# A change to a kernel

A Trainium2 kernel in raw Bass. Each change is traced through the code before it is run; then its result is given, and at the end why.

## The inputs

From the reference program:

~~~python
D_MODEL = 1024
BATCH = 1
SEQ = 256
DEPTH = 2
GRID_W = 64
CTX_LEN = 256
MLA_HEADS = 8
QK_NOPE = 64
QK_ROPE = 32
V_HEAD = 64
Q_LORA = 384
KV_LORA = 256
CONV_CH = 256
CONV_WIDTH = 31
SC_CH = 256
SC_WIDTH = 3
N_BRANCH = 3
D_FF = int(math.ceil(8 * D_MODEL / 3 / 256)) * 256
N_MOD = 6
ROPE_THETA = 10000.0
EPS = 1e-6
Q_BLOCK = 128
Q_A_END = Q_LORA
KV_A_END = Q_A_END + KV_LORA + QK_ROPE
GLU_END = KV_A_END + 2 * CONV_CH
SC_END = GLU_END + 3 * SC_CH
GATE_END = SC_END + N_BRANCH * D_MODEL
IN_COLS = GATE_END
kernel_name = 'hybrid_mla_conformer_shortconv_dit'
_drawn_inputs = setup_inputs
def setup_inputs(seed: int = 0) -> dict:
    key = jax.random.key(seed)
    ks = iter(jax.random.split(key, 32))
    def nrm(shape, scale):
        return jax.random.normal(next(ks), shape, jnp.float32) * scale
    def gain(shape):
        return 1.0 + nrm(shape, 0.02)
    return {
        'x': nrm((BATCH, SEQ, D_MODEL), 1.0),
        'c': nrm((BATCH, D_MODEL), 1.0),
        'ctx': nrm((BATCH, CTX_LEN, D_MODEL), 1.0),
        'c_ctx': nrm((D_MODEL,), 1.0),
        'w_mod': nrm((DEPTH, D_MODEL, N_MOD * D_MODEL), 0.5 * D_MODEL ** -0.5),
        'b_mod': nrm((DEPTH, N_MOD * D_MODEL), 0.01),
        'ln1_g': gain((DEPTH, D_MODEL)),
        'w_in': nrm((DEPTH, D_MODEL, IN_COLS), D_MODEL ** -0.5),
        'q_a_norm_g': gain((DEPTH, Q_LORA)),
        'w_q_b': nrm((DEPTH, Q_LORA, MLA_HEADS * (QK_NOPE + QK_ROPE)), Q_LORA ** -0.5),
        'kv_a_norm_g': gain((DEPTH, KV_LORA)),
        'w_kv_b': nrm((DEPTH, KV_LORA, MLA_HEADS * (QK_NOPE + V_HEAD)), KV_LORA ** -0.5),
        'w_mla_o': nrm((DEPTH, MLA_HEADS * V_HEAD, D_MODEL), (MLA_HEADS * V_HEAD) ** -0.5),
        'conv_dw': nrm((DEPTH, CONV_WIDTH, CONV_CH), CONV_WIDTH ** -0.5),
        'conv_dw_b': nrm((DEPTH, CONV_CH), 0.01),
        'conv_ln_g': gain((DEPTH, CONV_CH)),
        'conv_ln_b': nrm((DEPTH, CONV_CH), 0.01),
        'w_conv_o': nrm((DEPTH, CONV_CH, D_MODEL), CONV_CH ** -0.5),
        'sc_dw': nrm((DEPTH, SC_WIDTH, SC_CH), SC_WIDTH ** -0.5),
        'w_sc_o': nrm((DEPTH, SC_CH, D_MODEL), SC_CH ** -0.5),
        'w_o': nrm((DEPTH, D_MODEL, D_MODEL), D_MODEL ** -0.5),
        'ln2_g': gain((DEPTH, D_MODEL)),
        'w_ff1': nrm((DEPTH, D_MODEL, D_FF), D_MODEL ** -0.5),
        'w_ff3': nrm((DEPTH, D_MODEL, D_FF), D_MODEL ** -0.5),
        'w_ff2': nrm((DEPTH, D_FF, D_MODEL), D_FF ** -0.5),
        'final_g': gain((D_MODEL,)),
    }
def setup_inputs(seed=0):
    import zlib
    import numpy as np
    out = dict(_drawn_inputs(seed))
    spreads = {}
    factors = {'ctx': 4.631,
     'b_mod': 3.288,
     'ln1_g': 5.147,
     'q_a_norm_g': 27.337,
     'w_q_b': 2.718,
     'kv_a_norm_g': 26.359,
     'conv_dw_b': 64.0,
     'conv_ln_g': 200.0,
     'conv_ln_b': 200.0,
     'ln2_g': 21.222,
     'final_g': 23.082}
    for name, (base, spread) in spreads.items():
        noise = np.random.default_rng([zlib.crc32(name.encode()), seed]).standard_normal(out[name].shape)
        drawn = base * np.exp(spread * noise) if base else spread * noise
        out[name] = __import__('jax').numpy.asarray(drawn.astype(out[name].dtype))
    for name, factor in factors.items():
        out[name] = (out[name] * factor).astype(out[name].dtype)
    return out
~~~

## The kernel

This version passes the check below. Parts that the changes do not touch are left out, as marked.

~~~python
import math
from contextlib import ExitStack, contextmanager
import concourse.bass as bass
from concourse import mybir
D = 1024
SEQ = 256
DEPTH = 2
HEADS, NOPE, ROPE, VH = 8, 64, 32, 64
QL, KVL = 384, 256
CH = 256
TAPS, SC_TAPS = 31, 3
FF = 2816
GRID_W = 64
EPS = 1e-6
P = 128
DT = D // P
T = 2 * SEQ
# ... lines 18 to 21 left out
GATE0 = SC0 + 3 * CH
SCALE = (NOPE + ROPE) ** -0.5
CW = P
SLOTS = 4
SLOT = DT * CW
NMOD = 6
# ... lines 28 to 34 stand in the diff
ROWS = SCW + 2 * SC_TAPS
N_VEC = 9 + 1
FING, CVEC = 0, 8
# ... lines 38 to 42 left out
FF_GROUPS = [8, 8, 6]
HEAD_KINDS = ["keys", "queries", "values"]
AHEAD = 3
# ... lines 46 to 55 left out
class Tally:
    def __init__(self):
        self.n, self.var, self.step = 0, None, 0
    def now(self):
        return self.n if self.var is None else self.var * self.step + self.n
    def next(self):
        self.n += 1
        return self.now()
@contextmanager
def turns(eng, times, steps):
    before = [(t, t.n, k) for t, k in steps]
    with eng.Fori(0, times) as i:
        for t, _, k in before:
# ... lines 69 to 72 left out
        t.n, t.var, t.step = n + k * times, None, 0
class Tile:
    def __init__(self, bank, done, before, drained):
        self.bank, self.done, self.before, self.drained = bank, done, before, drained
class Place:
    def __init__(self):
        self.chunk, self.tiles, self.operand, self.unit, self.duo, self.square, self.added, self.heads, self.gates, self.mod = (Tally() for _ in range(10))
        self.turn = self.layers = 0
        self.uses = [Tally() for _ in range(4)]
        self.ring = 0
        self.z = 0
        self.split_by_slot = False
    def tile(self):
        b = self.ring % 4
        self.ring += 1
        before = self.uses[b].now()
        return Tile(b, self.tiles.next(), before, self.uses[b].next())
    @contextmanager
    def loop(self, eng, times, chunks=0, tiles=0, operands=0, units=0, duos=0, squares=0, heads=0, gates=0, mods=0, extra=()):
        self.ring = 0
        steps = [(self.chunk, chunks), (self.tiles, tiles), (self.operand, operands),
                 (self.unit, units), (self.duo, duos), (self.square, squares), (self.heads, heads), (self.gates, gates), (self.mod, mods), *extra]
        steps += [(u, (tiles - b + 3) // 4 if tiles > b else 0) for b, u in enumerate(self.uses)]
        assert times > 1 and chunks % SLOTS == 0
        with turns(eng, times, steps) as i:
            yield i
        self.ring = 0
def build(nc, x, c, ctx_in, c_ctx, w_mod, b_mod, ln1_g, w_in, q_a_norm_g, w_q_b, kv_a_norm_g,
# ... lines 101 to 105 left out
    with stack:
        def sb(name, shape, dt=F32):
            return stack.enter_context(nc.sbuf_tensor(name, shape, dt))
        def sem(name):
            return stack.enter_context(nc.semaphore(name))
# ... lines 111 to 116 left out
        G = sb("G", [P, DT, T])
        Uhi = sb("Uhi", [P, 9, T], F32R)
        Ulo = sb("Ulo", [P, 9, T], F32R)
        QT, CT0, AT0, CO0, SO0 = 0, 3, 5, 0, 2
        ATT = sb("ATT", [P, 7 * T])
# ... lines 122 to 125 left out
        PR = sb("PR", [P, 2, T])
        KR = PR[NOPE:NOPE + ROPE, 0, :]
        PAD = TAPS // 2
        U = sb("U", [P, 2, 2, SEQ + 2 * PAD])
        ACC = sb("ACC", [P, 2, T])
        C = sb("C", [P, 2, 2, SEQ + 2])
        BG = sb("BG", [P, 2, T])
        V = sb("V", [P, 4, HEADS * VH])
        SQ, TG = V[:, 0:2, :], V[:, 2:4, :]
        SUM = sb("SUM", [P, T])
        ROOT = sb("ROOT", [P, T])
        RSTD = sb("RSTD", [P, T])
        Z = sb("Z", [P, 2, T])
# ... lines 139 to 144 stand in the diff
        CTH = sb("CTH", [P, 16])
        CS = sb("CS", [P, 2, DT])
        CV = sb("CV", [P, DT, 32])
        WARM = sb("WARM", [P, 8])
        NM = sb("NM", [P, 2])
# ... lines 150 to 167 stand in the diff
        PT = stack.enter_context(nc.psum_tensor("probsT", [P, T], F32))
        PV = stack.enter_context(nc.psum_tensor("attended", [P, T], F32))
# ... lines 170 to 176 left out
        slot_free = sem("slot_free")
        hi_done = sem("hi_done")
        lo_done = [sem(f"lo_done{b}") for b in range(SLOTS)]
        mod_in = [sem(f"mod_in{b}") for b in range(MSLOTS)]
        first_in = [[sem(f"first_in{p}{e}") for e in range(2)] for p in range(PARTS)]
# ... lines 182 to 187 stand in the diff
        tile_done = sem("tile_done")
        drained = [sem(f"drained{b}") for b in range(4)]
# ... lines 190 to 206 left out
        pool_step = sem("pool_step")
# ... lines 208 to 213 left out
        cond_done = sem("cond_done")
# ... lines 215 to 218 left out
        def parts(kind, slot):
# ... lines 220 to 222 left out
            if kind == "keys":
                raw = Wraw[:, slot, 0:4 * P].rearrange("p (k h e d) -> p k h e d", k=2, h=2, e=2)
# ... lines 225 to 230 left out
            src = Wraw[:, slot, 0:groups * raw_w].rearrange("p (g n) -> p g n", g=groups)
            dst = [w[:, slot, 0:groups * packed_w].rearrange("p (g n) -> p g n", g=groups) for w in (Whi, Wlo)]
# ... lines 233 to 261 left out
        NS = [2, 1]
        half = [slice(s * SEQ, (s + 1) * SEQ) for s in range(2)]
# ... lines 264 to 270 left out
        def _(sp):
# ... lines 272 to 275 left out
            def load(w, row0, k, col, width):
                slot, n = at.chunk.n % SLOTS, at.chunk.n
                if at.chunk.var is not None:
                    sp.wait_ge(lo_done[slot], at.chunk.var * (at.chunk.step // SLOTS) + n // SLOTS)
                    sp.sem_inc(slot_free, 1)
                elif n >= SLOTS:
                    sp.wait_ge(lo_done[slot], n // SLOTS)
                sp.dma_start(Wraw[:, slot, 0:k * width].rearrange("p (k n) -> p k n", k=k),
                             w[row0:row0 + k * P, bass.ds(col, width)].rearrange(
                                 "(k p) n -> p k n", p=P)).then_inc(raw_in[slot], 16)
# ... lines 286 to 300 stand in the diff
                load(w_in[l], 0, DT, cols[n], ROPE if cols[n] == ROPE0 else CW)
            sp.dma_start(G[:, 0:4, :].rearrange("p (t h) n -> p t (h n)", t=2),
                         x[0].rearrange("(t p) d -> p t d", p=P)).then_inc(x_in, 16)
            sp.dma_start(G[:, 4:8, :].rearrange("p (t h) n -> p t (h n)", t=2),
# ... lines 305 to 318 left out
            for part in range(PARTS):
                if part == 2:
                    sp.wait_ge(sq_done, DT)
# ... lines 322 to 329 left out
            for l in range(DEPTH):
                wi = w_in[l]
# ... lines 332 to 364 left out
                    gate(PAIRS - 1, j)
                for j in range(4):
# ... lines 367 to 399 stand in the diff
                            down(i)
                    g0 += n
            for h in range(2):
                for j in range(2):
                    sp.wait_ge(out_ready, 2 * h + j + 1)
                    sp.dma_start(out[0, j * P:(j + 1) * P, h * T:(h + 1) * T],
                                 X[:, 2 * h + j, :]).then_inc(stored, 16)
            sp.wait_ge(stored, 64)
        @block.gpsimd
        def _(pool):
            at = Place()
            step = Tally()
            def mark(ins):
                ins.then_inc(pool_step, 1)
                return step.next()
# ... lines 415 to 423 stand in the diff
                v = mark(pool.memset(SUM[:, :], 0.0))
                pool.wait_ge(pool_step, v)
            def add_square(n):
# ... lines 427 to 430 left out
                pool.tensor_tensor(SUM[:, 0:n], SUM[:, 0:n], SQ[:, slot, 0:n], ALU.add).then_inc(sq_summed, 1)
                at.square.next()
                at.added.next()
            def look(kind="plain"):
                split_lo(pool, 0, at, kind)
# ... lines 436 to 442 left out
            pool.memset(U[:, :, :, :].rearrange("p a b c -> p (a b c)"), 0.0).then_inc(padded, 1)
# ... lines 444 to 502 left out
        def _(act):
            at = Place()
            def look(kind="plain"):
                split_hi(act, at, kind)
            def copy_out(dst, n=T, func=ACT.Copy, scale=1.0, m=P):
                t = at.tile()
                act.wait_ge(tile_done, t.done)
                act.activation(dst, banks[t.bank][0:m, 0:n], func, scale=scale).then_inc(drained[t.bank], 1)
                return t
            def square(src, n, i, count):
# ... lines 513 to 517 left out
                act.activation(SQ[:, slot, 0:n], src, ACT.Square).then_inc(sq_done, 1)
                at.square.next()
            def root(n, width):
                t = at.tile()
                act.wait_ge(tile_done, t.done)
                act.activation(ROOT[:, 0:n], banks[t.bank][:, 0:n], ACT.Sqrt, bias=EPS,
                               scale=1.0 / width).then_inc(root_done, 1)
            warmed = iter(range(8))
            def load_sqrt():
                w = next(warmed)
# ... lines 528 to 535 stand in the diff
                    act.wait_ge(mod_cols, at.turn)
                act.activation(ROW[:, 0:n], S[0][:, 0:n], ACT.Copy).then_inc(mod_rows, 1)
                at.turn += 1
            def operand(dst, src, z=True, scale=1.0):
# ... lines 540 to 542 left out
                act.activation(dst, src, ACT.Copy, scale=scale).then_inc(op_hi, 1)
# ... lines 544 to 571 left out
            for l in range(DEPTH):
# ... lines 573 to 705 left out
                outs = []
                def group(first_done=None):
                    before = outs[-2:]
                    for j in range(2):
                        look(next(nxt))
                        if before:
                            act.wait_ge(drained[before[j].bank], before[j].drained)
                        copy_out(TG[:, j, 0:TQ], TQ, ACT.Tanh, 0.5)
                        if j == 0 and first_done:
                            first_done()
                    for j in range(2):
                        look(next(nxt))
                        outs.append(at.tile())
# ... lines 719 to 739 left out
                act.wait_ge(tile_done, at.tiles.now() - 2)
                for k in range(DT):
                    t = outs[DT + k]
                    act.wait_ge(drained[t.bank], t.drained)
                    operand(Hhi[:, k, 0:TQ], G[:, k, 0:TQ], z=False, scale=0.5)
                def residual_squares(m):
# ... lines 746 to 757 stand in the diff
                for g, n in enumerate(FF_GROUPS):
                    last = g == len(FF_GROUPS) - 1
                    with at.loop(act, n // 2, chunks=4, tiles=4, operands=2) as i:
                        for j in range(2):
                            look()
                            t = at.tile()
                            act.wait_ge(tile_done, t.done)
                            act.activation(TG[:, j, 0:TQ], banks[t.bank][:, 0:TQ], ACT.Tanh,
                                           scale=0.5).then_inc(gate_tanh, 1)
                        for j in range(2):
                            look()
                            t = at.tile()
                            act.wait_ge(drained[t.bank], t.drained)
# ... lines 771 to 778 stand in the diff
                        for j in range(8):
                            if j < DT - AHEAD:
                                look()
                            residual_squares(j)
                    else:
                        if last:
                            at.ring = 0
                            for j in range(8):
                                if j == 6:
# ... lines 788 to 793 stand in the diff
                                for j in range(4):
                                    look()
                                    at.tile()
                root(SEQ if l == DEPTH - 1 else T, D)
            act.wait_ge(fin_z, DT)
            for h in range(2):
                for j in range(2):
                    t = at.tile()
                    act.wait_ge(tile_done, t.done)
                    act.activation(X[:, 2 * h + j, :], banks[t.bank][:, :], ACT.Copy).then_inc(out_ready, 1)
        @block.vector
        def _(dve):
            at = Place()
            step = Tally()
            add, mult, sub = ALU.add, ALU.mult, ALU.subtract
            def mark(ins):
                ins.then_inc(dve_step, 1)
                return step.next()
            def after_all():
                dve.wait_ge(dve_step, step.now())
            def settle():
                after_all()
                if at.operand.n:
                    dve.wait_ge(op_lo, at.operand.now())
            def look(kind="plain"):
                split_lo(dve, 1, at, kind)
            def full():
                t = at.tile()
                dve.wait_ge(tile_done, t.done)
# ... lines 823 to 825 left out
            def mod_add_part(part):
                at.turn += 1
                dve.wait_ge(mod_cols, at.turn)
                here = slice(part * PART, (part + 1) * PART)
                for s in range(2):
                    last = dve.tensor_tensor(
# ... lines 832 to 837 stand in the diff
                dve.wait_ge(mod_cols, at.turn)
                first = turn * TURN
                for s in range(2):
                    last = dve.tensor_tensor(
                        MOD[:, l, first:first + TURN, s].rearrange("p (j c) -> p c j", c=4),
                        PT[:, :].rearrange("p (c j r) -> p c j r", c=4, j=4)[:, :, :, s],
                        PAR[:, 2, first + l * NMOD * DT:first + l * NMOD * DT + TURN].rearrange("p (j c) -> p c j", c=4), add)
                last.then_inc(mod_done, 1)
# ... lines 846 to 851 left out
            def low(dst, src, hi, scale=None, shift=None):
                dve.wait_ge(op_hi, at.operand.now() + 1)
                if scale is not None:
                    ins = [dve.scalar_tensor_tensor(dst, src, scale, hi.bitcast(F32), mult, sub)]
                elif shift is not None:
                    ins = [dve.scalar_tensor_tensor(dst[:, h], src[:, h], b, hi[:, h].bitcast(F32), add, sub)
                           for h, b in shift]
                else:
                    ins = [dve.tensor_tensor(dst, src, hi.bitcast(F32), sub)]
# ... lines 861 to 882 left out
            def normed(l, n, tiles, raw0, to, gain):
                def low_part(k):
                    low(Ulo[:, to + k, 0:n], Z[:, k % 2, 0:n], Uhi[:, to + k, 0:n])
                for k in range(tiles):
                    settle()
                    dve.scalar_tensor_tensor(Z[:, k % 2, 0:n], G[:, raw0 + k, 0:n],
                                             PAR[:, l, gain + k:gain + k + 1], RSTD[:, 0:n],
                                             mult, mult).then_inc(z_done, 1)
# ... lines 891 to 893 left out
            def keep_raw(k, n):
                t = full()
                dve.wait_ge(sq_done, at.square.next())
                dve.tensor_copy(G[:, k, 0:n], banks[t.bank][:, 0:n]).then_inc(drained[t.bank], 1)
            t = full()
            dve.tensor_copy(PAR[:, 3, 0:CVEC + 2 * DT], banks[t.bank][:, 0:CVEC + 2 * DT]).then_inc(
                drained[t.bank], 1)
            dve.wait_ge(cond_tanh, 1)
            CSf = CS[:, :, :].rearrange("p s k -> p (s k)")
            mark(dve.scalar_tensor_tensor(CSf, CTH[:, :], 1.0, PAR[:, 3, CVEC:CVEC + 2 * DT], add, mult))
# ... lines 904 to 909 stand in the diff
                at.square.next()
            through(t)
            t = full()
            for b, n in enumerate((ROWS, ROWS, 2 * NMOD * DT)):
# ... lines 914 to 924 left out
            for l in range(DEPTH):
# ... lines 926 to 966 left out
                tanh_g.append(at.tile())
# ... lines 968 to 1088 left out
                def attended(m):
                    t = full()
                    dve.scalar_tensor_tensor(G[:, m, 0:TQ], G[:, m, 0:TQ], 1.0, banks[t.bank][:, 0:TQ],
                                             add, mult).then_inc(drained[t.bank], 1)
# ... lines 1093 to 1098 left out
                    if m < 3:
                        look(next(nxt))
                    do_taps(TAPS_IN_OUTPUT[l][m])
# ... lines 1102 to 1117 stand in the diff
                            dve.wait_ge(drained[before[j].bank], before[j].drained)
                        mark(dve.scalar_tensor_tensor(Z[:, j, 0:TQ], TG[:, j, 0:TQ], 1.0,
                                                      banks[t.bank][:, 0:TQ], add, mult))
                        after_all()
                        if j:
                            through(outs[-1])
                        dve.tensor_tensor(G[:, i * 2 + j, 0:TQ], G[:, i * 2 + j, 0:TQ], Z[:, j, 0:TQ],
                                          add).then_inc(drained[t.bank], 1)
                        outs.append(t)
                    do_taps(max(0, taps - 4))
# ... lines 1128 to 1163 left out
                def residual(m, mod):
                    t = full()
                    for s in range(NS[l]):
                        last = dve.scalar_tensor_tensor(X[:, m, half[s]], banks[t.bank][:, half[s]],
                                                        MOD[:, l, m + mod * DT, s:s + 1], X[:, m, half[s]],
                                                        mult, add)
                    last.then_inc(drained[t.bank], 1)
                    return t
                for j in range(DT):
# ... lines 1173 to 1192 stand in the diff
                            dve.scalar_tensor_tensor(Z[:, j, 0:TQ], TG[:, j, 0:TQ], 1.0, banks[t.bank][:, 0:TQ],
                                                     add, mult).then_inc(drained[t.bank], 1)
                        through(t)
# ... lines 1196 to 1217 stand in the diff
                take_root(T if l == 0 else SEQ, stat_root(l + 1, 0))
            for k in range(DT):
                dve.scalar_tensor_tensor(G[:, k, 0:SEQ], X[:, k, 0:SEQ], PAR[:, 3, FING + k:FING + k + 1],
                                         RSTD[:, 0:SEQ], mult, mult).then_inc(fin_z, 1)
        @block.tensor
        def _(pe):
            at = Place()
            def new_tile():
                t = at.tile()
                if not isinstance(t.before, int) or t.before > 0:
                    pe.wait_ge(drained[t.bank], t.before)
                return t
            def chunk():
# ... lines 1231 to 1233 left out
                else:
                    pe.wait_ge(lo_done[slot], at.chunk.var * (at.chunk.step // SLOTS) + (n // SLOTS + 1))
# ... lines 1236 to 1256 left out
            def tile_of(m, k, ops, o0, n, ready=None, width=None):
                _, last = gemm(chunk(), width or m, 0, m, k, ops, o0, n, ready)
                last.then_inc(tile_done, 1)
            def tiles_together(slots, ns, ready, before={}, inside={}):
                tiles = [new_tile() for _ in slots]
                for j in range(DT + 1):
                    if j in before:
                        before[j]()
                    if j < DT:
                        pe.wait_ge(op_hi, ready + j + 1)
                        for t, slot, n in zip(tiles, slots, ns):
                            w, dst = slice(j * P, (j + 1) * P), banks[t.bank][:, 0:n]
# ... lines 1269 to 1272 left out
                    if j:
                        pe.wait_ge(op_lo, ready + j)
                        for t, slot, n in zip(tiles, slots, ns):
                            w, dst = slice((j - 1) * P, j * P), banks[t.bank][:, 0:n]
# ... lines 1277 to 1282 left out
            def total(n, count):
# ... lines 1284 to 1289 left out
                    pe.wait_ge(sq_done, at.square.n - 1)
                    pe.matmul(banks[t.bank][:, 0:n], ONES[:, :], SQ[:, 1 - last, 0:n], start=True, stop=False)
# ... lines 1292 to 1311 stand in the diff
                for k in range(STEPS):
                    if k % 4 == 0:
                        pe.wait_ge(first_in[part][k // 4], 64)
                    raw = first_slot(part, k)
# ... lines 1316 to 1319 left out
            def mod_turn(blocks=4):
                if at.turn:
                    pe.wait_ge(mod_done, at.turn)
                at.turn += 1
                pe.wait_ge(mod_rows, at.turn)
                for f in range(blocks):
# ... lines 1326 to 1331 stand in the diff
            pe.transpose(banks[t.bank][:, 0:n], PST[0:n, 0, 3 * P:4 * P], IDN[0:n, 0:n]).then_inc(tile_done, 1)
            pe.wait_ge(cond_done, 1)
# ... lines 1334 to 1337 left out
            for k in range(DT):
                t = new_tile()
                for j in range(4):
                    src = G[:, 2 * j + k // 4, (k % 4) * P:(k % 4 + 1) * P]
# ... lines 1342 to 1356 left out
            for l in range(DEPTH):
# ... lines 1358 to 1364 left out
                seen = AHEAD
                at.square.n += 2
                if l:
                    mod_turn()
                def projection(n, m=P):
# ... lines 1370 to 1376 stand in the diff
                total(T, 2)
                for _ in range(2):
                    projection(TQ)
# ... lines 1380 to 1414 left out
                def gate_parts(*ends):
                    slot, t, j = chunk(), new_tile(), 0
                    for end in ends:
                        for j in range(j, end):
                            w, dst = slice(j * P, (j + 1) * P), banks[t.bank][:, 0:TQ]
# ... lines 1420 to 1436 left out
                def turn(d, h):
# ... lines 1438 to 1492 left out
                def mla(ready=None):
                    slot = chunk()
                    tiles = [new_tile() for _ in range(2)]
                    for j in range(4):
                        if ready and j == 3:
                            pe.wait_ge(op_lo, ready)
                        for q, t in enumerate(tiles):
                            dst, w = banks[t.bank][:, 0:TQ], slice(j * 2 * CW + q * P, j * 2 * CW + (q + 1) * P)
# ... lines 1501 to 1505 left out
                def over_channels(src):
                    t = new_tile()
                    for j in range(2):
                        last = pe.matmul(banks[t.bank][:, 0:TQ], ONES[:, :], src[:, j, 0:TQ], start=j == 0, stop=j == 1)
                    last.then_inc(tile_done, 1)
# ... lines 1511 to 1526 stand in the diff
                def squares_over_channels():
                    pe.wait_ge(conv_sq, l + 1)
                    over_channels(SQ)
                at.operand.n += 2
                group(SO0)
                group(SO0)
# ... lines 1533 to 1547 stand in the diff
                at.operand.n += DT
                for g, n in enumerate(FF_GROUPS):
                    last = g == len(FF_GROUPS) - 1
# ... lines 1551 to 1565 stand in the diff
                            at.ring = 0
                            hidden(0)
                        at.ring = 0
                    else:
                        with at.loop(pe, n // 2 - (1 if g == 0 else 0), chunks=4, tiles=4, operands=2):
                            hidden(0)
                    up = at.operand.n - n
                    def down(tiles):
                        for j in range(tiles):
# ... lines 1575 to 1590 stand in the diff
                tiles = [new_tile() for _ in range(2)]
                for k in range(4):
                    pe.wait_ge(fin_z, 4 * h + k + 1)
                    for j, t in enumerate(tiles):
# ... lines 1595 to 1601 left out
def kernel(**inputs):
# ... lines 1603 to 1607 left out
    for name in _INS:
        a = np.ascontiguousarray(inputs[name])
        arrays[f"in_{name}"] = a
        args.append(nc.dram_tensor(f"in_{name}", a.shape, mybir.dt.from_np(a.dtype), kind="ExternalInput").ap())
# ... lines 1612 to 1620 left out
    args.append(nc.dram_tensor("rope", (P, T), mybir.dt.float32, kind="ExternalInput").ap())
    args.append(nc.dram_tensor("out", (1, SEQ, D), mybir.dt.float32, kind="ExternalOutput").ap())
# ... lines 1623 to 1625 left out
~~~

## The check

Each version is built for the chip and then run in the instruction-level simulator with its race detector on. The run must end, and the outputs must be finite and agree with the reference within bounds. A version can fail by a data race, a semaphore race, a deadlock, NaN or inf, wrong values, a read of memory that it has not written, or a refusal by the build. The simulator fills memory that was never written with NaN and refuses most reads of bytes that still belong to an earlier tile. The race detector takes semaphore waits and drains, with what follows from them, as order. Queue order serves between TensorE's matmuls and transposes, except in the row-tile case below; on another engine it does not order a compute instruction's write after an earlier compute instruction's read, whatever the distance. It also counts as data races, when nothing orders them, two engines on one PSUM bank and 32-partition quadrant, reads included; two matmuls from different row tiles of one tiling mode into one bank and quadrant; and two Pool instructions in which different Q7 cores both read or both write the same 16 partitions, the cores being counted from each operand's start partition. A wait on an engine's compute instruction covers its earlier compute instructions. Most reads of SBUF or PSUM bytes last written under another tensor's name are refused, padding included.

## Change 1, to the kernel above

~~~diff
--- before.py
+++ after.py
@@ -28,7 +28,9 @@
 MSLOTS = 4
 TURN = 16
 STEPS = 8
-STEP_AFTER = (5, 6, 8, 9, 10, 12, 13, 14)
+STEP_AFTER = (5, 8, 11, 14)
+FOLDS_IN_GROUP = [0, 0, 2, 2, 2, 2, 2, 2]
+FOLDS_IN_OUTPUT = 4
 PARTS = 4
 PART = DT // PARTS
 LN1, LN2, QG, KVG, CB, LNG, LNB, CDW, SCW = 0, 8, 16, 19, 21, 23, 25, 27, 27 + 2 * TAPS
@@ -139,6 +141,7 @@
         TAB = sb("TAB", [P, T])
         IDN = sb("IDN", [P, P])
         ONES = sb("ONES", [P, P])
+        ROWSEL = sb("ROWSEL", [P, 64])
         PAR = sb("PAR", [P, 4, P])
         MOD = sb("MOD", [P, DEPTH, NMOD * DT, 2])
         AV = sb("AV", [P, DT, 2])
@@ -150,18 +153,26 @@
         RS = sb("RS", [P, 2])
         RR = sb("RR", [P, 2])
         PST = TG
+        def flat(ap):
+            return ap.rearrange("p a n -> p (a n)")
         def mod_slot(m, stage):
             if m < 3:
                 return ATT[:, m * 2 * T:(m + 1) * 2 * T]
-            last = {"projection": G[:, 6:8, :], "branches": PR[:, :, :]}.get(stage, ACC[:, :, :])
-            return last.rearrange("p a n -> p (a n)")
+            return flat({"projection": G[:, 6:8, :], "channels": ACC[:, :, :]}[stage])
+        def half_slot(m):
+            return flat(PR[:, :, :]) if m else ATT[:, 4 * T:6 * T]
+        def half_acc(s):
+            return ATT[:, s * 2 * T:(s + 1) * 2 * T]
+        def turn_acc(half, s):
+            a = 2 * (2 * half + s)
+            return flat(G[:, a:a + 2, :])
         def first_slot(part, k):
             if part == 2:
                 return G[:, k, :]
             if part == 1:
-                flat = (ACC[:, :, :].rearrange("p a n -> p (a n)"), BG[:, :, :].rearrange("p a n -> p (a n)"),
-                        U[:, :, :, :].rearrange("p a b n -> p (a b n)"), C[:, :, :, :].rearrange("p a b n -> p (a b n)"))
-                return flat[k // 2][:, k % 2 * T:(k % 2 + 1) * T]
+                space = (flat(ACC[:, :, :]), flat(BG[:, :, :]),
+                         U[:, :, :, :].rearrange("p a b n -> p (a b n)"), C[:, :, :, :].rearrange("p a b n -> p (a b n)"))
+                return space[k // 2][:, k % 2 * T:(k % 2 + 1) * T]
             return ATT[:, k * T:(k + 1) * T] if k < 6 else PR[:, k - 6, :]
         banks = [stack.enter_context(nc.psum_tensor(f"bank{b}", [P, T], F32)) for b in range(4)]
         S = [stack.enter_context(nc.psum_tensor(f"scores{b}", [P, T], F32)) for b in range(2)]
@@ -182,6 +193,10 @@
         first_used = sem("first_used")
         table_in = sem("table_in")
         mod_used = sem("mod_used")
+        half_in = [sem(f"half_in{b}") for b in range(2)]
+        half_used = sem("half_used")
+        turn_summed = sem("turn_summed")
+        selector = sem("selector")
         mod_rows = sem("mod_rows")
         mod_cols = sem("mod_cols")
         mod_done = sem("mod_done")
@@ -286,15 +301,18 @@
                 at.chunk.next()
             def mod(l, turn, k, half, stage):
                 m, n = at.mod.n % MSLOTS, at.mod.n
-                if at.mod.var is not None:
-                    sp.wait_ge(mod_used, at.mod.var * (at.mod.step // 2) + (n // 2 - 1))
-                    sp.sem_inc(slot_free, 1)
-                elif n >= MSLOTS:
-                    sp.wait_ge(mod_used, n // 2 - 1)
+                if n >= MSLOTS:
+                    sp.wait_ge(mod_used, n - MSLOTS + 1)
                 sp.dma_start(mod_slot(m, stage),
                              w_mod[l][bass.ds(k * P, P), (2 * turn + half) * D:(2 * turn + half + 1) * D]).then_inc(
                                  mod_in[m], 16)
                 at.mod.next()
+            def mod_half(n):
+                if n >= 2:
+                    sp.wait_ge(half_used, n - 1)
+                k, first = n % STEPS, (4 + n // STEPS) * D
+                sp.dma_start(half_slot(n % 2), w_mod[0][k * P:(k + 1) * P, first:first + D]).then_inc(
+                    half_in[n % 2], 16)
             def project(l, n):
                 cols = [KV0, KV0 + CW, GLU0 + CH, ROPE0, 0, CW, 2 * CW, GLU0 + CH + CW]
                 cols += [c0 + j * CW for c0 in (GLU0, SC0 + CH, SC0 + 2 * CH, SC0) for j in range(2)]
@@ -367,33 +385,55 @@
                     load(w_mla_o[l], 0, 4, j * 2 * CW, 2 * CW)
                 if l == 0:
                     sp.wait_ge(pv_done, len(duos_of(0)) * PAIRS)
-                for b, w in ((2, w_sc_o), (1, w_conv_o)):
-                    with at.loop(sp, 2, chunks=8, mods=4 if l == 0 else 0) as i:
-                        for g in range(2):
-                            for j in range(2):
-                                load(wi, 0, DT, i * (4 * CW) + (GATE0 + b * D + (2 * g + j) * CW), CW)
-                            for j in range(2):
-                                load(w[l], 0, 2, i * (4 * CW) + (2 * g + j) * CW, CW)
-                            if l == 0:
-                                for j in range(2):
-                                    mod(0, 2, i * 2 + (8 - 4 * b + g), j, "branches")
+                halves = iter(range(TURN))
+                def branch(b, w, i, g):
+                    for j in range(2):
+                        load(wi, 0, DT, i * (4 * CW) + (GATE0 + b * D + (2 * g + j) * CW), CW)
+                    for j in range(2):
+                        load(w[l], 0, 2, i * (4 * CW) + (2 * g + j) * CW, CW)
+                if l == 0:
+                    for g in range(8):
+                        branch(*((2, w_sc_o), (1, w_conv_o))[g // 4], g % 4 // 2, g % 2)
+                        if g:
+                            for _ in range(FOLDS_IN_GROUP[g]):
+                                mod_half(next(halves))
+                else:
+                    for b, w in ((2, w_sc_o), (1, w_conv_o)):
+                        with at.loop(sp, 2, chunks=8) as i:
+                            for g in range(2):
+                                branch(b, w, i, g)
                 for j in range(DT):
                     load(w_o[l], 0, DT, j * CW, CW)
+                    if l == 0 and j >= DT - FOLDS_IN_OUTPUT:
+                        mod_half(next(halves))
                 g0 = 0
                 for g, n in enumerate(FF_GROUPS):
-                    with at.loop(sp, n // 2, chunks=4, mods=4 if l == 0 else 0) as i:
-                        for b, w in enumerate((w_ff1, w_ff3)):
-                            for j in range(2):
-                                load(w[l], 0, DT, i * (2 * CW) + (g0 + j) * P, CW)
-                                if l == 0:
-                                    mod(1, g, i * 2 + b, j, "channels")
+                    def hidden(i, b):
+                        for j in range(2):
+                            load((w_ff1, w_ff3)[b][l], 0, DT, i * (2 * CW) + (g0 + j) * P, CW)
+                    if l == 0:
+                        def mods(count):
+                            for _ in range(count):
+                                mod(1, g, at.mod.n % TURN // 2, at.mod.n % 2, "channels")
+                        for i in range(n // 2):
+                            hidden(i, 0)
+                            if g or i:
+                                mods(2)
+                            hidden(i, 1)
+                            if g == 0 and i == 0:
+                                sp.wait_ge(half_used, TURN)
+                                sp.wait_ge(turn_summed, 2)
+                            mods(2 if g or i else 4)
+                    else:
+                        with at.loop(sp, n // 2, chunks=4) as i:
+                            for b in range(2):
+                                hidden(i, b)
                     def down(i):
                         for j in range(4):
                             load(w_ff2[l], g0 * P, n, i * (4 * CW) + j * CW, CW)
                     if l == 0 and n < STEPS:
                         down(0)
-                        for m in range(2 * n, TURN):
-                            mod(1, g, m // 2, m % 2, "channels")
+                        mods(TURN - 2 * n)
                         down(1)
                     else:
                         with at.loop(sp, 2, chunks=4) as i:
@@ -415,9 +455,12 @@
             v = mark(pool.memset(IDN[:, :], 0.0))
             pool.memset(CV[:, :, :], 0.0).then_inc(consts, 1)
             pool.memset(ONES[:, :], 1.0).then_inc(consts, 1)
+            mark(pool.memset(ROWSEL[:, :], 0.0))
             pool.wait_ge(pool_step, v)
             pool.affine_select(out=IDN[:, :], in_=IDN[:, :], compare_op=ALU.not_equal, fill=1.0,
                                base=0, pattern=[[-1, P]], channel_multiplier=1).then_inc(consts, 1)
+            pool.wait_ge(pool_step, step.now())
+            pool.memset(ROWSEL[:, 31:32], 1.0).then_inc(selector, 1)
             def clear_sum(roots):
                 if roots:
                     pool.wait_ge(root_done, roots)
@@ -528,8 +571,10 @@
                 act.activation(WARM[:, w:w + 1], ONES[:, 0:1], ACT.Sqrt)
             def mod_row(part=None):
                 n = T if part is None else P
-                if part is None:
-                    act.wait_ge(mod_used, STEPS * (at.turn - PARTS + 1))
+                if at.turn == PARTS:
+                    act.wait_ge(mod_used, TURN)
+                elif part is None:
+                    act.wait_ge(turn_summed, at.turn - PARTS + 1)
                 else:
                     act.wait_ge(first_used, part + 1)
                 if at.turn:
@@ -746,12 +791,12 @@
                     t = at.tile()
                     act.wait_ge(drained[t.bank], t.drained)
                     square(X[:, m, 0:TQ], TQ, m, DT)
-                if l == 0:
-                    mod_row()
                 load_sqrt()
                 for j in range(DT):
                     look()
                     residual_squares(j)
+                    if l == 0 and j == 5:
+                        mod_row()
                 root(TQ, D)
                 normed_h(l, 3, NS[l])
                 h0 = 0
@@ -771,8 +816,6 @@
                             act.activation(Uhi[:, i * 2 + j, 0:TQ], PR[:, j, 0:TQ],
                                            ACT.Copy).then_inc(op_hi, 1)
                             at.operand.next()
-                    if l == 0 and not last:
-                        mod_row()
                     if last:
                         load_sqrt()
                     if last and l == DEPTH - 1:
@@ -788,6 +831,13 @@
                                     mod_row()
                                 look()
                                 residual_squares(j)
+                            at.ring = 0
+                        elif l == 0:
+                            for j in range(8):
+                                if j == 4:
+                                    mod_row()
+                                look()
+                                at.tile()
                             at.ring = 0
                         else:
                             with at.loop(act, 2, chunks=4, tiles=4):
@@ -832,6 +882,39 @@
                         MOD[:, 0, 0:TURN, s].rearrange("p (h k) -> p h k", h=2)[:, :, here],
                         PT[:, 0:P].rearrange("p (h k r) -> p h k r", h=2, k=PART)[:, :, :, s],
                         PAR[:, 2, 0:TURN].rearrange("p (h k) -> p h k", h=2)[:, :, here], add)
+                last.then_inc(mod_done, 1)
+            def fold(raw, k, acc, done):
+                for s in range(2):
+                    c = CV[:, k, s:s + 1]
+                    if k == 0:
+                        last = dve.tensor_scalar(acc(s), raw, c, None, mult)
+                    else:
+                        last = dve.scalar_tensor_tensor(acc(s), raw, c, acc(s), mult, add)
+                last.then_inc(done, 1)
+            def fold_half(n):
+                dve.wait_ge(half_in[n % 2], 16 * (n // 2 + 1))
+                if n == STEPS:
+                    dve.wait_ge(turn_summed, 1)
+                elif n % STEPS:
+                    dve.wait_ge(half_used, n)
+                fold(half_slot(n % 2), n % STEPS, half_acc, half_used)
+            def fold_turn():
+                n = at.mod.n
+                dve.wait_ge(mod_in[n % MSLOTS], 16 * (n // MSLOTS + 1))
+                if n % TURN < 2:
+                    dve.wait_ge(turn_summed, n // TURN + 1)
+                else:
+                    dve.wait_ge(mod_used, n - 1)
+                fold(mod_slot(n % MSLOTS, "channels"), n % TURN // 2, lambda s: turn_acc(n % 2, s), mod_used)
+                at.mod.next()
+            def mod_add_halves():
+                at.turn += 1
+                dve.wait_ge(mod_cols, at.turn)
+                for s in range(2):
+                    last = dve.tensor_tensor(
+                        MOD[:, 0, 2 * TURN:3 * TURN, s].rearrange("p (h j b) -> p h b j", h=2, j=4),
+                        PT[:, :].rearrange("p (h b j r) -> p h b j r", h=2, b=2, j=4)[:, :, :, :, s],
+                        PAR[:, 2, 2 * TURN:3 * TURN].rearrange("p (h j b) -> p h b j", h=2, j=4), add)
                 last.then_inc(mod_done, 1)
             def mod_add(l, turn):
                 at.turn += 1
@@ -904,6 +987,8 @@
             after_all()
             dve.wait_ge(consts, 3)
             dve.tensor_scalar(CV[:, :, 0:2].rearrange("p k s -> p s k"), CS[:, :, :], 0.5, None, mult).then_inc(cond_done, 1)
+            dve.wait_ge(cond_done, 1)
+            at.mod.n = TURN
             for k in range(DT):
                 t = full()
                 dve.tensor_copy(X[:, k, :], banks[t.bank][:, :]).then_inc(drained[t.bank], 1)
@@ -1102,16 +1187,21 @@
                 settle()
                 dve.wait_ge(q_ready, at.heads.now())
                 outs = []
+                halves = iter(range(TURN))
                 def group(i, taps=0, first_done=None):
-                    gates, before = [], outs[-2:]
+                    gates, before, folds = [], outs[-2:], FOLDS_IN_GROUP[len(outs) // 2] if l == 0 else 0
                     for j in range(2):
                         look(next(nxt))
                         gates.append(at.tile())
                         if j == 0 and first_done:
                             first_done()
                         do_taps(max(0, min(2, taps - 2 * j)))
+                        if j and folds:
+                            fold_half(next(halves))
                     for j in range(2):
                         look(next(nxt))
+                        if j and folds > 1:
+                            fold_half(next(halves))
                         t = full()
                         dve.wait_ge(drained[gates[j].bank], gates[j].drained)
                         if before:
@@ -1173,20 +1263,25 @@
                     if j == 0:
                         look()
                     if l == 0 and j == 0:
-                        mod_add(0, 2)
                         dve.wait_ge(mod_done, at.turn)
+                    if l == 0 and j == DT - 1:
+                        mod_add_halves()
                     residual(j, 2)
                     if j:
                         look()
+                    if l == 0 and j < FOLDS_IN_OUTPUT:
+                        fold_half(next(halves))
                 at.square.n += DT
                 gains(l, 3, LN2, NS[l])
                 take_root(TQ, stat_root(l, 4))
                 normed_h(l, 3, NS[l])
                 for g, n in enumerate(FF_GROUPS):
-                    with at.loop(dve, n // 2, chunks=4, tiles=4, operands=2, gates=2) as i:
+                    def hidden(i):
                         free = [at.uses[2 + j].now() for j in range(2)]
                         for j in range(2):
                             look()
+                            if l == 0:
+                                fold_turn()
                             t = full()
                             dve.wait_ge(gate_tanh, at.gates.next())
                             dve.wait_ge(drained[2 + j], free[j])
@@ -1196,22 +1291,39 @@
                         dve.wait_ge(op_lo, at.operand.now())
                         for j in range(2):
                             look()
+                            if l == 0:
+                                fold_turn()
                             t = full()
                             dve.scalar_tensor_tensor(PR[:, j, 0:TQ], Z[:, j, 0:TQ], 0.5, banks[t.bank][:, 0:TQ],
                                                      mult, mult).then_inc(drained[t.bank], 1)
                             low(Ulo[:, i * 2 + j, 0:TQ], PR[:, j, 0:TQ], Uhi[:, i * 2 + j, 0:TQ])
+                    if l == 0:
+                        for i in range(n // 2):
+                            at.ring = 0
+                            hidden(i)
+                        at.ring = 0
+                    else:
+                        with at.loop(dve, n // 2, chunks=4, tiles=4, operands=2, gates=2) as i:
+                            hidden(i)
                     if g == len(FF_GROUPS) - 1 and l == DEPTH - 1:
                         for j in range(8):
                             residual(j, 5)
                             if j < DT - AHEAD:
                                 look()
+                    elif l == 0:
+                        for j in range(8):
+                            residual(j, 5)
+                            look()
+                            if n < STEPS and j < TURN - 2 * n:
+                                fold_turn()
+                        at.ring = 0
+                        if g < len(FF_GROUPS) - 1:
+                            mod_add(1, g)
                     else:
                         with at.loop(dve, 2, chunks=4, tiles=4) as i:
                             for j in range(4):
                                 residual(i * 4 + j, 5)
                                 look()
-                        if l == 0 and g < len(FF_GROUPS) - 1:
-                            mod_add(1, g)
                 at.square.n += DT
                 if l == 0:
                     gains(1, 0, LN1, 2)
@@ -1292,20 +1404,33 @@
                 pe.wait_ge(sq_done, at.square.n)
                 pe.matmul(banks[t.bank][:, 0:n], ONES[:, :], SQ[:, last, 0:n],
                           start=False, stop=True).then_inc(tile_done, 1)
-            def mod_step(stage):
-                k = at.mod.n // 2 % STEPS
-                if k == 0 and at.turn:
-                    pe.wait_ge(mod_rows, at.turn)
+            def mod_step():
+                k = at.mod.n // 2
                 raw = []
                 for _ in range(2):
                     m, n = at.mod.n % MSLOTS, at.mod.n
                     pe.wait_ge(mod_in[m], 16 * (n // MSLOTS + 1))
-                    raw.append(mod_slot(m, stage))
+                    raw.append(mod_slot(m, "projection"))
                     at.mod.next()
                 for j in range(4):
                     last = pe.matmul(S[0][32 * j:32 * (j + 1), :], CV[:, k, :],
                                      raw[j // 2][:, (j % 2) * T:(j % 2 + 1) * T], start=k == 0, stop=k == STEPS - 1)
-                last.then_inc(mod_used, 1)
+                    if j % 2:
+                        last.then_inc(mod_used, 1)
+            def over_inputs(dst, src):
+                for s in range(2):
+                    for j in range(4):
+                        last = pe.matmul(S[0][32 * j:32 * (j + 1), dst], ROWSEL[:, 31 - s:63 - s], src(s, j),
+                                         start=s == 0, stop=s == 1)
+                last.then_inc(turn_summed, 1)
+            def sum_half(h):
+                pe.wait_ge(half_used, STEPS * (h + 1))
+                n = T // 2
+                over_inputs(slice(h * n, (h + 1) * n), lambda s, j: half_acc(s)[:, j * n:(j + 1) * n])
+            def sum_turn(g):
+                pe.wait_ge(mod_rows, at.turn)
+                pe.wait_ge(mod_used, TURN * (g + 2))
+                over_inputs(slice(0, T), lambda s, j: turn_acc(j // 2, s)[:, j % 2 * T:(j % 2 + 1) * T])
             def first_steps(part):
                 if part:
                     pe.wait_ge(mod_rows, part)
@@ -1326,6 +1451,7 @@
                     last = pe.transpose(PT[:, f * P:(f + 1) * P], ROW[:, f * P:(f + 1) * P], IDN[:, :])
                 last.then_inc(mod_cols, 1)
             pe.wait_ge(consts, 3)
+            pe.wait_ge(selector, 1)
             pe.wait_ge(shared_in, 48)
             t = new_tile()
             n = CVEC + 2 * DT
@@ -1370,7 +1496,10 @@
                     nonlocal seen
                     tile_of(m, DT, H, 0, n, o)
                     if l == 0 and seen in STEP_AFTER:
-                        mod_step("projection")
+                        if seen == STEP_AFTER[0]:
+                            pe.wait_ge(mod_rows, at.turn)
+                        mod_step()
+                        mod_step()
                     seen += 1
                 projection(T, 2 * ROPE)
                 projection(TQ)
@@ -1511,16 +1640,16 @@
                 mla(at.operand.n)
                 for _ in range(3):
                     mla()
-                def group(o0, first_done=None):
+                def group(o0, first_done=None, half_done=None):
                     for j in range(2):
                         tile_of(P, DT, H, 0, TQ)
                         if j == 0 and first_done:
                             first_done()
+                    if half_done:
+                        half_done()
                     pe.wait_ge(op_lo, at.operand.n)
                     for j in range(2):
                         tile_of(P, 2, O, o0, TQ)
-                    if l == 0:
-                        mod_step("branches")
                 def mean_over_channels():
                     pe.wait_ge(conv_a, l + 1)
                     over_channels(ACC)
@@ -1533,15 +1662,18 @@
                 group(SO0, mean_over_channels)
                 group(SO0, squares_over_channels)
                 at.operand.n += 2
-                for _ in range(4):
-                    group(CO0)
+                for g in range(4, 8):
+                    half_done = l == 0 and sum(FOLDS_IN_GROUP[:g]) == STEPS
+                    group(CO0, None, (lambda: sum_half(0)) if half_done else None)
                 o = at.operand.n
                 at.operand.n += DT
                 first_tiles((TQ,) * 2, o)
-                if l == 0:
-                    mod_turn()
                 for j in range(2, DT):
                     tile_of(P, DT, H, 0, TQ, o)
+                    if l == 0 and j == 5:
+                        sum_half(1)
+                    if l == 0 and j == 6:
+                        mod_turn()
                 at.square.n += DT
                 total(TQ, DT)
                 o = at.operand.n
@@ -1551,15 +1683,11 @@
                     def hidden(done):
                         for j in range(done, 4):
                             tile_of(P, DT, H, 0, TQ, o)
-                            if l == 0 and j % 2:
-                                mod_step("channels")
                         at.operand.next()
                         at.operand.next()
                     if g == 0:
                         at.ring = 0
                         first_tiles((TQ,) * AHEAD, o)
-                        if l == 0:
-                            mod_step("channels")
                         hidden(AHEAD)
                     if l == 0:
                         for _ in range(n // 2 - (1 if g == 0 else 0)):
@@ -1575,16 +1703,15 @@
                             tile_of(P, n, O, 0, TQ, up)
                     if last and l == DEPTH - 1:
                         down(8)
-                    elif last:
-                        down(4)
-                        while at.mod.n % TURN:
-                            mod_step("channels")
-                        down(4)
+                    elif l == 0:
+                        down(6 if last else 4)
+                        sum_turn(g)
+                        down(2 if last else 4)
+                        if not last:
+                            mod_turn()
                     else:
                         with at.loop(pe, 2, chunks=4, tiles=4):
                             down(4)
-                        if l == 0:
-                            mod_turn()
                 at.square.n += DT
                 total(SEQ if l == DEPTH - 1 else T, DT)
             for h in range(2):
~~~

### Trace

**1. Hunks in order.**
- Constants: `STEP_AFTER` becomes `(5, 8, 11, 14)`; `FOLDS_IN_GROUP` and `FOLDS_IN_OUTPUT` are new.
- SBUF: new `ROWSEL`, 256 bytes per partition. New views: `half_slot` (ATT 4T:6T, PR), `half_acc` (ATT 0:4T), `turn_acc` (all of G). `flat` is now a function.
- Semaphores: `half_in`, `half_used`, `turn_summed`, `selector`.
- SP: `mod` waits per chunk, `mod_half` is added, and the layer 0 loops over the branches and the hidden chunks are unrolled.
- Pool builds ROWSEL. ACT moves its `mod_row` calls and waits.
- DVE gains `fold_half`, `fold_turn` and `mod_add_halves`.
- PE keeps `mod_step` for the projection only and gains `sum_half` and `sum_turn`.

**2. ROWSEL.** Is the column written over the clear safely? `mark(pool.memset(ROWSEL...))` makes `pool_step` 2, and `pool.wait_ge(pool_step, step.now())` waits for 2 before column 31 is set. PE waits `selector` 1. In `ROWSEL[:, 31 - s:63 - s]`, s=0 takes 31:63 with the one in column 0; s=1 takes 30:62 with it in column 1. Row 32j+s therefore gets the partition sum, and the other rows get finite zeros. Slices stay inside 64 columns. All four operand sources are fp32 in SBUF and N is at most 512.

**3. PSUM bits in S[0].** Does the second half destroy the first? `sum_half(1)` starts groups in columns 256:512 of the bank that holds columns 0:256. The Trainium skill's PSUM page says `first_mm` clears bits and not data, and the first half is already complete. Within one call, j selects a separate quadrant and s=1 follows s=0 in each, so no open group is broken.

**4. Projection turn.** `mod_step` runs twice at each of four places, so k is 0..7. It increments after j=1 and j=3, 16 in all, which matches ACT's `mod_used, TURN` at turn 4. SP chunk 4 waits 1 and chunk 15 waits 12, each the release of the chunk four earlier. The SP calls for this stage are left out. Pairing shifts each use by at most one tile while four slots hold two steps, so no printed line closes a cycle.

**5. Half folds, first to last.** `half_in[n % 2]` reaches 16 for n=0 and 128 for n=15. SP's n=2 waits `half_used` 1 and n=15 waits 14: the slot's previous fold is complete. Fold 1 waits 1, fold 7 waits 7. Fold 8 waits `turn_summed` 1, which follows PE's wait for 8, so both the accumulator reads and the earlier writes are ordered. The first write to ATT 0:4T comes after `half_in`, whose DMA SP issued after `pv_done`. DVE waits `cond_done` once before it reads CV as a scalar.

**6. Can the half folds deadlock?** Sums of folds are 8 before group 6, so only g=6 calls `sum_half(0)`, after its two gate tiles. Fold 8 comes in DVE's group 6 after the gate looks, and PE's gate tiles need nothing later from DVE. With look-ahead 3, DVE in group g looks at the first chunk of group g+1 before folding. SP reaches that load after two `mod_half` calls that need only folds of group g-1. Group 7 behaves alike. In the output, half 12 follows the load of chunk 4, whose slot was freed by chunk 0's split; half 15 follows chunk 7, freed by chunk 3's split, and waits 14. The cycle stays open.

**7. The third turn.** PE takes output tile 5, waits `half_used` 16 (met at DVE j=3), and makes `turn_summed` 2. ACT at j=5 has turn 5, so it waits 5-4+1=2. PE's `mod_turn` follows tile 6; DVE takes `mod_cols` before residual 7, while PE issues tile 7 afterwards. Nobody waits backwards.

Layout: PT column is f·128+32j+s, f=2h+b, for source column h·1024+j·256+b·128+p. `(h j b)` and `(h b j r)` in `mod_add_halves` agree. Three free dimensions fit the tensor_tensor layout of three 3-D patterns.

**8. MOD read after write.** Formerly the wait on `mod_done` followed `mod_add(0, 2)`. Now it covers only the earlier turn, which `residual(j, 2)` reads. The vector page says its DRAIN does not order such a read, so a wait is required. The printed lines do not decide this. It remains open.

**9. Memory taken by the full turns.** SP waits `half_used` 16 and `turn_summed` 2 before chunks 16..19 go to ATT and ACC, so `half_acc` and `half_slot(0)` are done. DVE writes G first in fold 16, after `turn_summed` 2. That follows output tile 5, whose operands came from G with `op_hi` and `op_lo` waited by PE. `PR[:, j, 0:TQ]` is written after fold 16, hence after fold 15's read of PR. Whether `normed_h` uses G cannot be seen.

**10. Full turn counts.** Group 0 loads 4+3·4=16 chunks, group 1 16, group 2 12+4. Folds match: 4 per trip, plus `j < 4` in the last down part. Fold 18 waits `mod_used` 17, which covers fold 16; fold 32 waits `turn_summed` 3. The PE waits are 32, 48 and 64. PE's 16 increments finish before DVE's first, through `turn_summed` 2, so the two sources are ordered.

Flow: during trip 0 DVE looks at FF chunk 6 after fold 18. SP loads it after mods 20 and 21, which need 17 and 18; folds 16 and 17 gave them. In trip 3, chunk 31 waits 28, met by fold 27. For group 2, DVE looks at down chunk 4 at j=1; SP's chunk 63 waits 60, met by fold 59.

**11. Sums and rows in the down parts.** PE issues four tiles, sums, then four; ACT copies at j=4 with `turn_summed` 3 or 4. `sum_turn` waits `mod_rows` before overwriting S[0]. In the last group, folds end at j=3, PE sums after six tiles, and ACT waits 5 at j=6. `turn_acc(j // 2, s)` with columns `j % 2 * T` gives source column 512j+x, as `mod_add` expects. Layer 1's G writes through `keep_raw` follow `full()` on tiles issued after the last sum.

**12. Rings and unrolling.** Eight ACT `at.tile()` calls equal eight DVE residual tiles and eight PE tiles; each ring ends at a multiple of four. DVE's unrolled `hidden(i)` resets the ring each trip, and its tallies advance by four tiles and two operands, as ACT's loop does, and by two gates.

**13. Weighing.** No fault is established. The riskiest new access is fold 16 writing G and reading the slots formerly holding `half_acc`, closed by `dve.wait_ge(turn_summed, n // TURN + 1)` and SP's `turn_summed` 2. The doubt that remains is the wait inside `gains` and other left-out uses of G. The expected outcome is a pass; if wrong, a data race on MOD is likeliest.

Verdict before the run: it passes the check (chance of passing: 75 in 100).

### Result

The version passed the check.

## Why change 1 passed

A near version deadlocked:

~~~text
DeadlockException: Deadlock detected!
simulate(): machine quiescent with 42 timeline(s) still parked — deadlock:
  core 0 I-1150: parked on SemWait { wait: SyncWait { sync_type: semaphore, id: 144, ant_name: Some("sq_done"), wait_mode: sem_ge_imm, wait_value: Some(14), wait_reg: None }, receive_overhead_ns: 35 }
  core 0 I-1973: parked on SemWait { wait: SyncWait { sync_type: semaphore, id: 108, ant_name: Some("raw_in3"), wait_mode: sem_ge_imm, wait_value: Some(288), wait_reg: None }, receive_overhead_ns: 4 }
[cut]
~~~

From that version to this one:

~~~diff
--- before.py
+++ after.py
@@ -405,5 +405,5 @@
                 for j in range(DT):
                     load(w_o[l], 0, DT, j * CW, CW)
-                    if l == 0 and j < FOLDS_IN_OUTPUT:
+                    if l == 0 and j >= DT - FOLDS_IN_OUTPUT:
                         mod_half(next(halves))
                 g0 = 0
~~~

The easiest place to break was where SP interleaves the `w_o` loads with the last four half-row DMAs. In DVE's group 7, fold 11 comes after its last `look(next(nxt))`, which with `AHEAD = 3` concerns `w_o` chunk 2.

With `j < FOLDS_IN_OUTPUT`, SP issues chunk 0, half 12, chunk 1, then half 13. Half 13 waits `half_used` 12, which is fold 11. Fold 11 waits behind the split of chunk 2, which SP loads only after half 13. That is a cycle.

With `j >= DT - FOLDS_IN_OUTPUT`, chunks 0 to 4 precede half 12, so fold 11 can run. Half 15 waits `half_used` 14, which is fold 13. That fold needs half 13 and the split of chunk 4, both issued earlier.

The message fits. `raw_in3` at 288 is the eighteenth load into slot 3, likely a `w_o` chunk that was never loaded. `sq_done` at 14 is likely the first residual square, after 8+3+2 earlier ones. The loads of the heads, `nxt` and the body of `split_lo` are not printed, so the exact chunk is not pinned. The rule comes from the code's own waits and each engine's in-order issue, and the message confirms that a deadlock results.

On a chip. No chip run of this version is shown, and a pass in the simulator leaves that open.

The trace in hindsight. The forecast was right. Step 6 decided it: it placed half 12 after chunk 4 and half 15 after chunk 7 with its wait of 14, and said that group 7 behaves like the groups before it. It did not spell out that fold 11 needs `w_o` chunk 2, the point where the near version stopped. The look-ahead of 3 in steps 6 and 10 rests on the left-out `nxt` and `split_lo`; step 4 rests on left-out SP calls, and step 9 on the left-out body of `normed_h`. The pass settles, for the simulator only, step 8's doubt about a wait before `gains` reads MOD and step 9's about other uses of G.

To carry over. When DMAs with back-pressure waits are interleaved with weight loads on one in-order queue, take each wait's producer and list the loads that engine must consume first, look-ahead included. Every one of them must be issued before the waiting DMA.
